# A change to a kernel

A Trainium2 kernel in Tile. Each change is traced through the code before it is run; then its result is given, and at the end why.

## The inputs

From the reference program:

~~~python
D_MODEL = 1024
BATCH = 1
SEQ = 512
DEPTH = 1
N_META = 16
BLOCK = 128
MLA_HEADS = 8
QK_NOPE = 64
QK_ROPE = 32
V_HEAD = 64
Q_LORA = 256
KV_LORA = 128
ROPE_THETA = 10000.0
MLA_WIDTH = MLA_HEADS * V_HEAD
CONV_CH = 512
CONV_K = 31
CONV_WIDTH = CONV_CH
MIX_WIDTH = MLA_WIDTH + CONV_WIDTH
IN_COLS = 2 * CONV_CH + Q_LORA + KV_LORA + QK_ROPE
N_KEYS = 128
N_EXPERTS = N_KEYS * N_KEYS
PEER_HEADS = 8
PEER_DK = 128
PEER_DK_HALF = PEER_DK // 2
PEER_TOPK = 16
PEER_CHUNK = 128
NORM_EPS = 1e-6
DEPTH_2 = 2
N_A_LAYERS = DEPTH_2 // 2
N_B_LAYERS = DEPTH_2 - N_A_LAYERS
CONV_WIDTH_2 = 3
FFN_HIDDEN = -(-8 * D_MODEL // (3 * 256)) * 256
N_HEADS = 16
N_KV_GROUPS = 4
HEADS_PER_GROUP = N_HEADS // N_KV_GROUPS
HEAD_DIM = 64
L_CMP = 32
D_CMP = 16
L_SLC = 64
N_SEL = 16
WINDOW = 512
CMP_HIDDEN = 256
Q_BLOCK = 64
N_KV_SETS = 6
RMS_EPS = 1e-5
NEG_INF = -1e30
FORCE_BONUS = 1e4
_drawn_inputs = setup_inputs
def setup_inputs(seed=0):
    out = dict(first_inputs(seed))
    for name, value in second_inputs(seed + 1).items():
        if name != "x":
            out[name + "_2"] = value
    return out
def setup_inputs(seed=0):
    import zlib
    import numpy as np
    out = dict(_drawn_inputs(seed))
    spreads = {}
    factors = {'g_q': 3.397,
     'b_conv_ln': 3.054,
     'g_out_attn': 3.25,
     'g_out_conv': 3.24,
     'g_ffn_norm': 7.147,
     'kv_norm_2': 8.0,
     'cmp_pe_k_2': 22.827,
     'cmp_pe_v_2': 60.604,
     'b_norm_2': 8.0,
     'f_norm_2': 3.506}
    for name, (base, spread) in spreads.items():
        noise = np.random.default_rng([zlib.crc32(name.encode()), seed]).standard_normal(out[name].shape)
        drawn = base * np.exp(spread * noise) if base else spread * noise
        out[name] = __import__('jax').numpy.asarray(drawn.astype(out[name].dtype))
    for name, factor in factors.items():
        out[name] = (out[name] * factor).astype(out[name].dtype)
    return out
~~~

## The kernel

This version passes the check below. Parts that the changes do not touch are left out, as marked.

~~~python
import math
from contextlib import ExitStack
import numpy as np
import concourse.bass as bass
import concourse.tile as tile
from concourse import mybir
F32 = mybir.dt.float32
F32R = mybir.dt.float32r
F16 = mybir.dt.float16
U32 = mybir.dt.uint32
AF = mybir.ActivationFunctionType
OP = mybir.AluOpType
AX = mybir.AxisListType
PSUM = bass.MemoryType.PSUM
D = 1024
T = 512
M0 = 16
TP = T + M0
HF = TP // 2
# ... lines 20 to 23 left out
def _cols_layout():
    pos = 0
    for name, n in (("g_mix", 8), ("g_ffn", 8), ("g_final", 8), ("a_norm", 8), ("kv_norm", 8), ("b_norm", 8),
                    ("f_norm0", 8), ("f_norm1", 8), ("final_norm", 8), ("g_q", 2), ("g_kv", 1), ("conv_b", 4),
                    ("g_ln", 4), ("b_ln", 4), ("g_oa", 4), ("g_oc", 4), ("conv_w", 124), ("a_conv", 24)):
        COLS[name] = (pos, n)
        pos += n
    return -(-(pos + 8) // 16) * 16 - 8
NCOL = _cols_layout()
# ... lines 33 to 39 stand in the diff
CN = 1
N0 = 20
N1 = 24
N2 = 31
N3 = 0
NDB = 1
# ... lines 46 to 52 stand in the diff
GB = 3
GU = 1
FE = (5, 10)
QG = 1
DC = ()
# ... lines 58 to 60 left out
GP_ = 2
# ... lines 62 to 73 left out
EP = (2, 3)
NN = ((0, 1), (2, 3), ())
NSAP = (("s", 1, 3), ("m", 1, 3), ("o", 1, 2))
HF_ = (5, 7)
HU = (0, 3)
# ... lines 79 to 85 stand in the diff
        self.pieces, self.la_load, self.la_split = pieces, la_load, la_split
        self.pos = self.nload = self.nsplit = 0
        self.r, self.hl, self.width = {}, {}, width
        self.on_pool = set()
    def pump(self, load_to, split_to):
# ... lines 91 to 98 left out
        while self.nsplit < min(split_to + 1, len(self.pieces)):
# ... lines 100 to 102 left out
            nc.scalar.copy(hi[:, :n], t[:, :n])
# ... lines 104 to 115 left out
    V, S, PE, GP = nc.vector, nc.scalar, nc.tensor, nc.gpsimd
# ... lines 117 to 120 left out
def _body(tc, nc, V, S, PE, GP, A, out, upto, tap, ctx):
    def pool(stack, name, bufs=1, **kw):
        if kw.get("space") != bass.MemoryType.DRAM:
# ... lines 124 to 128 left out
    xp = pool(ctx, "xp")
# ... lines 130 to 137 left out
    def psum_set(kind):
# ... lines 139 to 141 left out
        for tag, banks, bufs in PSUM_SETS[kind]:
            psums[tag] = (pool(pstack[0], f"ps_{kind}_{tag}", bufs, space=PSUM), banks)
    def bank(tag="m"):
        p, n = psums[tag]
        return p.tile([128, 512 * n], F32, name=tag)
    psum_set("gemm")
    pieces = []
    for f in range(6):
        pieces.append(A["w_in"][f])
    for p in (A["w_in"][6], A["w_uq"][0], A["w_in"][7], A["w_uq"][1], A["w_in"][8], A["w_in"][9], A["w_ukv"]):
        pieces.append(p)
    for f in range(10, 12):
        pieces.append(A["w_in"][f])
    on_pool = set()
    for d in range(8):
        if d in PW:
            on_pool.add(len(pieces))
        pieces.append(A["w_out"][d])
    for f in range(8):
        pieces.append(A["wq"][f])
    ahead = [c for c in range(128) if c % 8 < AHEAD + (c >= 128 - 8 * EXTRA)]
    runs = []
    for b in range(0, 128, RUN):
# ... lines 165 to 167 left out
        runs.append((fr[:m], sp_, fr[m:]))
    fresh = [c for f0, _, f1 in runs for c in f0 + f1]
    for n, c in enumerate(ahead + fresh):
        if n >= len(ahead) + PF or n < len(ahead) and n % 6 in PA:
            on_pool.add(len(pieces))
        pieces.append(A["u"][c])
    for f in range(24):
        pieces.append(A["a_w_in"][f])
    for d in range(8):
        pieces.append(A["a_w_out"][d])
    def ffn_pieces(i):
        for f in range(2 * NF):
            pieces.append(A["w_gu"][i, f])
        for d in range(8):
            for a, b in ((0, 8), (8, 16), (16, 22)):
                pieces.append(A["w_down"][i, d][:, a * 128:b * 128])
    ffn_pieces(0)
    for f in range(8):
        pieces.append(A["w_kv"][f])
    for q in range(4):
        pieces.append(A["w_kvv"][q])
    for f in (8, *range(8)):
        pieces.append(A["w_qg"][f])
    for d in range(8):
        pieces.append(A["w_o"][d])
# ... lines 193 to 203 left out
    ident = cst.tile([128, 128], F32, name="ident")
    nc.scalar.dma_start(ident, A["ident"])
# ... lines 206 to 209 left out
    def col(name, i=0):
        p, n = COLS[name]
        return cols[:, p + i:p + i + 1]
    def r32(ap):
        return ap.bitcast(F32)
    def split(hi, lo, src, g):
        if g is None:
            S.copy(hi, src)
            V.tensor_tensor(lo, src, r32(hi), op=OP.subtract)
        else:
            S.activation(hi, src, AF.Copy, scale=g)
            V.scalar_tensor_tensor(lo, src, g, r32(hi), op0=OP.mult, op1=OP.subtract)
    def mm3(ps, w, wc, xh, xl, first, last):
        wh, wl = w[0][:, wc:wc + 128], w[1][:, wc:wc + 128]
        PE.matmul(ps, lhsT=wh, rhs=xh, start=first, stop=False)
        PE.matmul(ps, lhsT=wh, rhs=xl, start=False, stop=False)
        PE.matmul(ps, lhsT=wl, rhs=xh, start=False, stop=last)
# ... lines 227 to 235 left out
        ps = bank()
# ... lines 237 to 243 left out
    class Norm:
# ... lines 245 to 247 left out
        def add(self, src, g=1.0, eng=None):
# ... lines 249 to 255 left out
        def blocks(self):
            return [(i, slice(i * 128, min(i * 128 + 128, self.n)), min(128, self.n - i * 128))
                    for i in range(-(-self.n // 128))]
        def rows_mm(self, ps=None):
            self.ps = bank() if ps is None else ps
            for i, sl, m in self.blocks():
                PE.matmul(self.ps[:m, i:i + 1], lhsT=self.acc[:, sl], rhs=ones[:, 0:1], start=True, stop=True)
        def rows_fin(self, dim, e):
# ... lines 264 to 266 left out
            parts = [(128, slice(0, 4))] + [(m, slice(i, i + 1)) for i, sl, m in self.blocks() if m < 128]
            for m, c in parts:
                S.activation(sd[:m, c], self.ps[:m, c], AF.Sqrt, bias=eps[:m, e:e + 1], scale=1.0 / dim)
            for m, c in parts:
                V.reciprocal(r[:m, c], sd[:m, c])
            return r
        def spread(self, r, name="rq", ps=None, own=None):
            ps = bank() if ps is None else ps
            dg = sm.tile([128, TP], F32, name="sq")
            for i, sl, m in self.blocks():
                V.tensor_scalar(dg[:m, sl], ident[:m, :m], r[:m, i:i + 1], None, op0=OP.mult)
            rb = (own or sm).tile([128, TP], F32, name=name, bufs=1)
            PE.matmul(ps[:, :T], lhsT=ones, rhs=dg[:, :T], start=True, stop=True)
            S.copy(rb[:, :T], ps[:, :T])
            if self.n > T:
# ... lines 282 to 284 left out
                S.copy(rb[:, T:], ps[:, :m])
# ... lines 286 to 289 left out
        def finish(self, dim, e, name="rB", own=None):
            return self.spread(self.rows(dim, e), name, own=own)
    def xtile(p, h="xh", l="xl", n=8, c=T, bufs=None):
        return p.tile([128, n, c], F32R, name=h, bufs=bufs), p.tile([128, n, c], F32R, name=l, bufs=bufs)
# ... lines 294 to 304 left out
    with ExitStack() as st:
        b1 = pool(st, "b1")
        wk = pool(st, "wk", 2)
# ... lines 308 to 314 left out
        vt.append(vm)
# ... lines 316 to 319 left out
        xh, xl = xtile(xp, c=TP)
        nrm = Norm(TP)
        ws.pump(0, 0)
        for k in range(8):
            split(xh[:, k], xl[:, k], hT[:, k], col("g_mix", k))
# ... lines 325 to 327 left out
        def gemm_tp(w, kc, x_h, x_l, c0=0, ps=None, ks=None):
            if ps is None:
                ps = bank("d")
            for k in ks or range(kc):
                wh, wl = (w[i][:, c0 + k * 128:c0 + k * 128 + 128] for i in range(2))
                for a in range(2):
                    o = ps[:, a * 512:a * 512 + HF]
                    sl = slice(a * HF, (a + 1) * HF)
                    PE.matmul(o, lhsT=wh, rhs=x_h[:, k, sl], start=k == 0, stop=False)
                    PE.matmul(o, lhsT=wh, rhs=x_l[:, k, sl], start=False, stop=False)
                    PE.matmul(o, lhsT=wl, rhs=x_h[:, k, sl], start=False, stop=k == kc - 1)
            return ps
        def glu_b(pb):
            tb = wk.tile([128, TP], F32, name="tb")
            V.tensor_tensor(h2(tb), halves(pb), h2(rB), op=OP.mult)
# ... lines 343 to 345 left out
        def glu_a(j, sg, pa):
            ta = wk.tile([128, TP], F32, name="tb")
            V.scalar_tensor_tensor(h2(ta), halves(pa), 0.5, h2(rB), op0=OP.mult, op1=OP.mult)
            V.scalar_tensor_tensor(cb[:, j, 14:], sg, 1.0, ta, op0=OP.add, op1=OP.mult)
        def conv_d(j, lo, hi):
            for i in range(lo, hi):
                w = col("conv_w", 31 * j + i)
                if i == lo and (lo == 0 or j in CB):
                    V.tensor_scalar(cacc[j], cb[:, j, i:i + T], w, col("conv_b", j), op0=OP.mult, op1=OP.add)
# ... lines 355 to 357 left out
        def conv_a(j, n):
            both = j in CB
            acc = wk.tile([128, T], F32, name="cva", bufs=1) if both else cacc[j]
            for i in range(n):
                w = col("conv_w", 31 * j + i)
                if i == 0:
                    S.activation(acc, cb[:, j, 0:T], AF.Identity, scale=w, bias=0.0 if both else col("conv_b", j))
# ... lines 365 to 372 left out
            if both:
                dq.append(join())
            elif n < 31:
                dq.append(conv_d(j, n, 31))
        def start_conv(j, n):
            if n:
                aq.append(conv_a(j, n))
            if j in CB or not n:
                dq.append(conv_d(j, n, 31))
# ... lines 382 to 401 left out
        def conv_norm():
# ... lines 403 to 430 left out
            for j in range(4):
                S.activation(cacc[j], cacc[j], AF.Silu, bias=col("b_ln", j), scale=col("g_ln", j))
                split(xmh[:, j], xml[:, j], cacc[j], col("g_oc", j))
# ... lines 434 to 437 left out
            rc.append(nl)
# ... lines 439 to 445 left out
        rB = nrm.finish(D, 0)
        cq = wka.tile([128, 2, T], F32, name="cq")
        nq = Norm(T)
        for j in range(2):
# ... lines 450 to 457 left out
            V.tensor_tensor(cq[:, j], ps, rB[:, M0:], op=OP.mult)
            nq.add(cq[:, j])
        ps = gemm_tp(get(), 8, xh, xl)
        nq.rows_mm()
        ckv = wka.tile([128, TP], F32, name="ckv")
        V.tensor_tensor(h2(ckv), halves(ps), h2(rB), op=OP.mult)
# ... lines 464 to 466 left out
        ps = gemm_tp(get(), 8, xh, xl)
        rq = nq.spread(rq)
        rkv = nkv.finish(128, 0, "rkv", wka)
        cqh, cql = xtile(wka, "cqh", "cql", 2)
        for j in range(2):
            V.scalar_tensor_tensor(cq[:, j], cq[:, j], col("g_q", j), rq, op0=OP.mult, op1=OP.mult)
            split(cqh[:, j], cql[:, j], cq[:, j], None)
        krf = wk.tile([64, TP], F32, name="tb")
        V.tensor_tensor(h2(krf), halves(ps)[:64], h2(rB)[:64], op=OP.mult)
        pb = gemm_tp(get(), 8, xh, xl)
        V.scalar_tensor_tensor(ckv, ckv, col("g_kv"), rkv, op0=OP.mult, op1=OP.mult)
        kvh, kvl = xtile(wka, "kvh", "kvl", 1, TP)
        split(kvh[:, 0], kvl[:, 0], ckv, None)
# ... lines 480 to 483 left out
        V.tensor_tensor(kr1, kr1, kr2, op=OP.add)
        sg = glu_b(pb)
        for a in range(0, 8, 2):
            V.tensor_copy(kh[64:96, a:a + 2], kr1[:, None].to_broadcast([32, 2, TP]))
# ... lines 488 to 512 left out
        for c in range(4):
            ps = gemm_tp(w, 1, kvh, kvl, c * 128)
            S.copy(h2(kh[0:64, 2 * c]), halves(ps)[0:64])
            V.tensor_copy(h2(kh[0:64, 2 * c + 1]), halves(ps)[64:128])
        for b in range(4):
            ps = bank()
            sl = slice(b * 128, b * 128 + 128)
            PE.matmul(ps, lhsT=kvh[:, 0, sl], rhs=w[0][:, 512:], start=True, stop=False)
            PE.matmul(ps, lhsT=kvh[:, 0, sl], rhs=w[1][:, 512:], start=False, stop=False)
            PE.matmul(ps, lhsT=kvl[:, 0, sl], rhs=w[0][:, 512:], start=False, stop=True)
            (V.tensor_copy if b % 2 else S.copy)(vt[b], ps)
        ps = bank()
        PE.matmul(ps[:M0], lhsT=ckv[:, T:], rhs=w[2][:, 512:], start=True, stop=True)
        S.copy(vm, ps[:M0])
# ... lines 527 to 531 left out
        PO = [sum(NK[:i]) for i in range(4)]
        QT = [512, 512, 384, 256, 128]
        TO = [sum(QT[:j]) for j in range(5)]
        Pb = [wkb.tile([128, sum(NK)], F32, name=f"P{z}") for z in range(3)]
        Tb = [wkb.tile([128, sum(QT)], F32, name=f"PT{z}") for z in range(2)]
# ... lines 537 to 560 left out
        def at_s(h):
            P = Pb[h % 3]
# ... lines 563 to 566 left out
            for i in range(4):
                q = qh(h)[:96, i * 128:(i + 1) * 128]
                L = M0 + 128 * (i + 1)
                if i < 3:
                    PE.matmul(views[i], lhsT=q, rhs=kh[:, h, :L], start=True, stop=True)
# ... lines 572 to 575 left out
            for i in range(4):
                L = M0 + 128 * (i + 1)
                x = P[:, PO[i]:PO[i] + L]
                m0 = sm4[:, 0, i:i + 1]
                if i < 3:
                    V.tensor_tensor_reduce(x, in0=views[i], in1=tri[:, TP - L:], scale=1.0, scalar=3.0e38,
                                           op0=OP.add, op1=OP.min, accum_out=m0)
                else:
                    V.tensor_tensor_reduce(x[:, :M0], in0=sA[:, 416:432], in1=tri[:, :M0], scale=1.0, scalar=3.0e38,
                                           op0=OP.add, op1=OP.min, accum_out=m0)
                    V.tensor_tensor_reduce(x[:, M0:], in0=sD, in1=tri[:, M0:], scale=1.0, scalar=m0,
                                           op0=OP.add, op1=OP.min, accum_out=m0)
                S.activation(x, x, AF.Exp, bias=sm4[:, 0, i:i + 1], scale=-1.0, accum_out=sm4[:, 1, i:i + 1])
                yield
        def at_n(h, ii):
            P, sm4 = Pb[h % 3], sms[h]
            if 0 in ii:
                V.reciprocal(sm4[:, 2], sm4[:, 1])
            for i in ii:
                x = P[:, PO[i]:PO[i] + M0 + 128 * (i + 1)]
                V.tensor_scalar(x, x, sm4[:, 2, i:i + 1], None, op0=OP.mult)
        def at_t(h, b):
            P, PT = Pb[h % 3], Tb[h % 4]
# ... lines 599 to 601 left out
            for j in blocks:
                n = 128 if j < 4 else M0
                for i in range(max(j - 1, 0), 4):
                    PE.transpose(pt[:n, c:c + 128], P[:, PO[i] + 128 * j:PO[i] + 128 * j + n], ident)
                    c += 128
            n = QT[blocks[0]]
            (V.tensor_copy if b in MC else S.copy)(PT[:, TO[b]:TO[b] + n], pt[:, :n])
            if b == 3:
                S.copy(PT[:M0, TO[4]:TO[4] + 128], pt[:M0, n:n + 128])
        def at_o(h, js):
# ... lines 612 to 619 left out
            if js[-1] == 4:
                na.add(ob[c])
                z = zt(c, F32R)
                XM.append((z[:, 0], z[:, 1]))
                split(*XM[c], ob[c], col("g_oa", c))
        more, done = rest(), None
        for k in range(12):
            if k == 2:
                done = next(more, 1)
                psum_set("mlb")
                xc.append(xp.tile([128, 2, 4, T], F32R, name="xh"))
                tx = xp.tile([128, 2, sum(QT)], F32, name="xl")
# ... lines 632 to 634 left out
            for b in range(4):
# ... lines 636 to 648 left out
                if done == 1 and not (aq or dq):
                    cq_.append(conv_norm())
# ... lines 651 to 653 left out
        if done == 1:
            tick(100, 100)
            cq_.append(conv_norm())
# ... lines 657 to 667 left out
    H = [hT[:, k, M0:] for k in range(8)]
    def dump():
        for k in range(8):
            nc.sync.dma_start(out[k * 128:(k + 1) * 128, :], H[k])
    if upto <= 0:
        return dump()
    with ExitStack() as st:
        with st0 as st1:
            with ExitStack() as st2:
                xq = pool(st2, "xq")
                kbd = xq.tile([128, 8, 256], F32, name="kbd")
                nc.gpsimd.dma_start(kbd, A["keys"])
                xgh, xgl = xtile(xq, "xgh", "xgl")
                def product(X, n, rname, step, evac, il, ir):
                    todo, rb, pss = [], None, {}
                    def part(d, ks):
# ... lines 684 to 687 left out
                        for k in ks:
                            mm3(pss[d], pss["w"], (d % 2) * 512 + k * 128, *X[k], k == 0, k == 3)
                    def done(e):
                        step()
                        t = xq.tile([128, T], F32, name="tn", bufs=2)
                        V.tensor_tensor(t, pss[e], rb, op=OP.mult)
                        V.tensor_tensor(H[e], t, H[e], op=OP.add)
# ... lines 695 to 711 left out
                product(XM, na, "rB", cstep, lambda d: None, *IL[0])
# ... lines 713 to 715 left out
                def low(d):
                    V.scalar_tensor_tensor(xgl[:, d], H[d], col("g_ffn", d), r32(xgh[:, d]), op0=OP.mult, op1=OP.subtract)
                def enter_p(d):
                    S.activation(xgh[:, d], H[d], AF.Copy, scale=col("g_ffn", d))
                    if d:
                        low(d - 1)
                    nrm.add(H[d], eng=GP if d < P2 else V)
                    if d == 7:
                        low(7)
# ... lines 725 to 733 stand in the diff
                r4 = rB = None
                prev = None
                sS = []
                def scores(h, qT):
                    if h == 0:
# ... lines 739 to 742 left out
                        PE.matmul(ps[:, i * 256:(i + 1) * 256], lhsT=qT[:, i * 128:(i + 1) * 128],
                                  rhs=kbd[:, h], start=True, stop=True)
                    for i in range(4):
                        S.activation(sS[2 * i + h // 4][:, h % 4].rearrange("p a n -> p (a n)"), ps[:, i * 256:(i + 1) * 256],
                                     AF.Copy, scale=r4[:, i:i + 1])
# ... lines 748 to 757 stand in the diff
                    qT = xq.tile([128, T], F32, name="qT", bufs=2)
                    S.copy(qT, ps)
                    if h == 0:
                        r4 = nrm.rows(D, 0)
                    elif h == 1:
                        rB = nrm.spread(r4, "rB")
                    if prev is not None:
                        scores(*prev)
                    prev = (h, qT)
                    for k in ((), (0, 1))[h] if h < 2 else (h,):
                        norm_x(k)
                scores(*prev)
                dup = gx.tile([128, len(GROUPS), 128], F32, name="dup")
                xt = []
# ... lines 772 to 778 stand in the diff
                    S.copy(xt[a], ps)
            ig = pool(st1, "ig")
            wk = pool(st1, "wk2", 2)
            iop = ig.tile([128, 128, 2], F16, name="iop")
            nc.gpsimd.dma_start(iop, A["iop"])
            dr = pool(ctx, "dr", 1, space=bass.MemoryType.DRAM)
            gd = dr.tile([NSB, 128, 128, SUB], F32, name="gd")
            ad = {c: dr.tile([128, TD], F32, name=f"ad{c}") for c in ahead}
            def u_chunk(c, p, bufs=3):
                w = ws.get()
                ps = bank()[:, :TD]
                mm_late(ps, w, 0, [xnh[:, k, :TD] for k in range(8)], [xnl[:, k, :TD] for k in range(8)])
# ... lines 791 to 820 stand in the diff
                    t0, m, P = groups[a]
# ... lines 822 to 847 stand in the diff
                    if gat and next(gat[0], 1):
                        gat.pop(0)
            def top16(chains):
                for dv, di, src, tmp in chains:
                    V.max(dv[:, 0:8], src)
# ... lines 853 to 861 left out
            def rank(i, heads):
                if 0 in heads:
                    rk[i] = (wk.tile([128, 8, 2, 16], F32, name="sv", bufs=1),
                             wk.tile([128, 8, 2, 16], U32, name="si", bufs=1),
                             wk.tile([128, 8, 16], F32, name="ts", bufs=1),
                             wk.tile([128, 8, 16], U32, name="tp", bufs=1))
                sv, si, ts, tp = rk[i]
                for h in heads:
                    ch = []
                    for u in range(4):
                        tmp = wk.tile([128, 128], F32, name="tmp", bufs=4)
                        ch.append((sv[:, h + u // 2, u % 2], si[:, h + u // 2, u % 2],
# ... lines 874 to 879 left out
                    for u in range(2):
                        c = wk.tile([128, 112], F32, name="cand", bufs=2)
                        s0, s1 = sv[:, h + u, 0], sv[:, h + u, 1]
                        V.tensor_tensor(c[:, 0:64].rearrange("p (a b) -> p a b", a=4),
                                        s0[:, 0:4, None].to_broadcast([128, 4, 16]),
                                        s1[:, None, :].to_broadcast([128, 4, 16]), op=OP.add)
                        V.tensor_tensor(c[:, 64:112].rearrange("p (a b) -> p a b", a=12),
                                        s0[:, 4:16, None].to_broadcast([128, 12, 4]),
                                        s1[:, None, 0:4].to_broadcast([128, 12, 4]), op=OP.add)
                        tmp = wk.tile([128, 128], F32, name="tmp", bufs=4)
                        ch.append((ts[:, h + u], tp[:, h + u], c, tmp[:, :112]))
                    top16(ch)
                    yield 3.0
            def decode(i):
                sv, si, ts, tp = rk.pop(i)
                tpf = tp.rearrange("p h k -> p (h k)")
                ii = wk.tile([128, 8, 128], U32, name="ol")[:, :4]
# ... lines 897 to 906 left out
                V.tensor_tensor(fl[:, 2:4], fl[:, 2:4], fl[:, 4, None].to_broadcast([128, 2, 128]), op=OP.mult)
# ... lines 908 to 910 left out
                V.tensor_tensor(ge, ts, ts[:, :, 0:1].to_broadcast([128, 8, 16]), op=OP.subtract)
                yield 2.2
                S.activation(ge, ge, AF.Exp)
                for p in range(2):
                    sif = wk.tile([128, 16, 8, 2], F16, name="sif", bufs=1)
                    S.copy(sif, si[:, :, p].rearrange("p h a -> p a h")[:, :, :, None]
                           .to_broadcast([128, 16, 8, 2]))
                    eq = wk.tile([128, 16, 128], F16, name="o0", bufs=1)
                    V.tensor_tensor(eq.rearrange("p a (n t) -> p a n t", t=2),
                                    fl[:, p].rearrange("p (n t) -> p n t", t=2)[:, None]
                                    .to_broadcast([128, 16, 64, 2]),
                                    iop[:, 0:16, None, :].to_broadcast([128, 16, 64, 2]), op=OP.is_equal)
                    yield 1.3
                    e = eq.rearrange("p a (h k t) -> p (a h) k t", h=8, t=2)
                    V.tensor_tensor(e, e, sif.rearrange("p a h t -> p (a h) t")[:, :, None, :]
                                    .to_broadcast([128, 128, 8, 2]), op=OP.mult)
# ... lines 927 to 931 left out
                gs = wk.tile([128, 2, 8], F32, name="gs", bufs=1)
                V.tensor_reduce(gs[:, 0], ge, op=OP.add, axis=AX.X)
                V.reciprocal(gs[:, 1], gs[:, 0])
                V.tensor_tensor(ge, ge, gs[:, 1, :, None].to_broadcast([128, 8, 16]), op=OP.mult)
                yield 1.0
# ... lines 937 to 943 stand in the diff
                    gat.append(gathered())
                    gstep()
                    if i * 8 >= NSB:
                        return
                pt = bank()
                for p in range(3):
                    PE.transpose(pt[:, p * 128:(p + 1) * 128], id01[:, p], ident)
                tk = wk.tile([128, 4, 128], F16, name="tk")
                S.copy(tk[:, 0:2].rearrange("p a n -> p (a n)"), pt[:, 0:256])
# ... lines 953 to 956 left out
            def onehots(tk, s):
                def bc(r):
                    return tk[:, r, s * SUB:(s + 1) * SUB].rearrange("p (b t) -> p b t", t=2)[:, :, None, :] \
                        .to_broadcast([128, SUB // 2, 128, 2])
                ib = iop[:, None].to_broadcast([128, SUB // 2, 128, 2])
                o1 = wk.tile([128, SUB // 2, 128, 2], F16, name="o1")
                o0 = wk.tile([128, SUB // 2, 128, 2], F16, name="o0", bufs=1)
                oh = wk.tile([128, SUB // 2, 128, 2], F16, name="oh")
                ol = wk.tile([128, SUB // 2, 128, 2], F16, name="ol")
                V.tensor_tensor(o1, ib, bc(1), op=OP.is_equal)
                yield 1.3
                V.tensor_tensor(o0, ib, bc(0), op=OP.is_equal)
                yield 1.8
                V.tensor_tensor(oh, o0, bc(2), op=OP.mult)
                yield 1.8
                V.tensor_tensor(ol, o0, bc(3), op=OP.mult)
                yield 1.8
                return o1, oh, ol
            def build_g(i, s, o1, oh, ol):
                stg = wk.tile([128, 128, SUB], F32, name="stg")
                for q in range(SUB // 4):
                    ps = bank()
                    for t in range(4):
                        tt = 4 * q + t
                        l = o1[:, tt // 2, :, tt % 2]
# ... lines 982 to 987 left out
            def routing():
# ... lines 989 to 991 left out
                for n, i in enumerate(tiles):
# ... lines 993 to 997 left out
                    for s in range(min(8, NSB - 8 * i)):
                        a = yield from onehots(tk, s)
                        late.append((i, s) + a)
# ... lines 1001 to 1008 left out
            for c in ahead:
                a = u_chunk(c, wk)
                nc.scalar.dma_start(ad[c], a)
                budget = min(budget, 0.0) + BUD
# ... lines 1013 to 1026 left out
        vs_ = pool(st, "vs", 4)
        order = [f0 + sp_ + f1 for f0, sp_, f1 in runs]
        order[0] = runs[0][0] + runs[0][2] + runs[0][1]
        vst = Stream(nc, vs_, "vr", vs_, "vh", "vl", [A["vr"][c * 128:c * 128 + 128, h * 512:h * 512 + 512] for o in order for h in range(2) for c in o],
                     3, 2, 512)
        gt, aw, nw = {}, {}, {}
# ... lines 1033 to 1040 stand in the diff
            aw[c] = pk.tile([128, TD], F32, name="act", bufs=6)
            nc.sync.dma_start(aw[c], ad[c])
        def w_prod(c):
            r = c // RUN
            a = aw[c]
            V.tensor_tensor(a.rearrange("p (b t) -> p b t", t=SUB), a.rearrange("p (b t) -> p b t", t=SUB),
                            gt[r][:, :, c % RUN, :], op=OP.mult)
        def w_split(c):
            a = aw.pop(c)
            hi = pk.tile([128, TD], F32R, name="wth", bufs=RUN + 2)
            lo = pk.tile([128, TD], F32R, name="wtl", bufs=RUN + 2)
            split(hi, lo, a, None)
# ... lines 1053 to 1056 left out
        def v_pass(r, h, steps, after=None):
            acc = [bank("d") for _ in range(2)]
            for j, c in enumerate(order[r]):
                w = vst.get()
                for d in range(4):
                    mm3(acc[d // 2][:, (d % 2) * 512:(d % 2) * 512 + TD], w, d * 128, nw[c][0], nw[c][1],
# ... lines 1063 to 1065 left out
                if j in GV:
# ... lines 1067 to 1071 left out
            for d in range(2):
                k = 4 * h + 2 * d
                V.tensor_tensor(hT[:, k:k + 2, M0:M0 + TD], acc[d].rearrange("p (a t) -> p a t", a=2)[:, :, :TD],
                                hT[:, k:k + 2, M0:M0 + TD], op=OP.add)
# ... lines 1076 to 1078 left out
        def enter(ks):
            if ks[0] == 0:
                st9["n"] = Norm(T), Norm(T)
                st9["x"] = xtile(xp)
                gfa = sm.tile([128, 16], F32, name="gfa", bufs=1)[:, :8]
                V.tensor_tensor(gfa, cols[:, slice(COLS["g_final"][0], COLS["g_final"][0] + 8)],
                                cols[:, slice(COLS["a_norm"][0], COLS["a_norm"][0] + 8)], op=OP.mult)
                st9["g"] = gfa
            for k in ks:
                split(st9["x"][0][:, k], st9["x"][1][:, k], H[k], st9["g"][:, k:k + 1])
            for k in ks:
                st9["n"][0].add(H[k])
                st9["n"][1].add(H[k], col("g_final", k))
        def skew(seq, ahead_):
            st_ = {}
            for j, c in enumerate(seq):
                if c is not None:
                    st_.setdefault(j - ahead_, []).insert(0, (w_prod, c))
                    st_.setdefault(j - ahead_ + 1, []).append((w_split, c))
# ... lines 1098 to 1117 left out
        for j, c in enumerate(sp_[6 - nf:]):
            steps0.setdefault(j, []).append((load_a, c))
        for r in range(len(runs)):
# ... lines 1121 to 1123 left out
            else:
                steps0.setdefault(LG, []).append((load_g, 1))
# ... lines 1126 to 1131 left out
            for j, c in enumerate(sp_):
                steps.setdefault(max(0, len(f0) + j - 2), []).append((load_a, c))
# ... lines 1134 to 1145 left out
    with ExitStack() as st:
        la = pool(st, "la")
        wk = pool(st, "wk3", 2)
# ... lines 1149 to 1158 left out
        yh, yl = xtile(la, "yh", "yl")
        R = None
        for j in range(8):
            ps = prod()
            if R is None:
# ... lines 1164 to 1173 left out
                R = n2.spread(t[:, 3], "rB", bank("d"))
# ... lines 1175 to 1177 left out
                first.append(gemm(ws.get(), xh, xl))
# ... lines 1179 to 1185 left out
            V.tensor_scalar(u, cv[:, 0:T], col("a_conv", 3 * j), None, op0=OP.mult)
            for i in (1, 2):
                V.scalar_tensor_tensor(u, cv[:, i:i + T], col("a_conv", 3 * j + i), u, op0=OP.mult, op1=OP.add)
# ... lines 1189 to 1192 left out
            split(yh[:, j], yl[:, j], y, None)
            V.scalar_tensor_tensor(H[j], H[j], col("g_final", j), r1, op0=OP.mult, op1=OP.mult)
        nrm = Norm(T)
        for d in range(8):
            ps = gemm(ws.get(), yh, yl)
            V.tensor_tensor(H[d], ps, H[d], op=OP.add)
            if d == 0:
                xh, xl = xtile(xp)
            split(xh[:, d], xl[:, d], H[d], col("f_norm0", d))
            nrm.add(H[d])
    if upto <= 3:
        return dump()
    def ffn(xh, xl, nrm, after, ends=None):
        with ExitStack() as st:
            fp = pool(st, "fp")
            wk = pool(st, "wkf", 2)
            ah, al = xtile(fp, "ah", "al", NF)
            pn = gemm(ws.get(), xh, xl)
            r = nrm.rows(D, 1)
            for f in range(NF):
                ps, pu = pn, gemm(ws.get(), xh, xl)
                if f == 0:
                    rB = nrm.spread(r, "rB")
# ... lines 1216 to 1218 left out
                V.tensor_tensor(t, ps, rB[:, :T], op=OP.mult)
                S.activation(t, t, AF.Silu)
                V.tensor_tensor(t, t, rB[:, :T], op=OP.mult)
                a = wk.tile([128, T], F32, name="fa")
                V.tensor_tensor(a, pu, t, op=OP.mult)
                split(ah[:, f], al[:, f], a, None)
            for d in range(8):
                if d == 7 and ends is not None:
                    pss = [bank() for _ in range(2)]
                    w = [ws.get()]
                    def part(z, fs):
                        for f in fs:
                            sl = slice(z * 256, z * 256 + 256)
                            mm3(pss[z][:, :256], w[f // 8], f % 8 * 128, ah[:, f, sl], al[:, f, sl], f == 0, f == NF - 1)
# ... lines 1233 to 1245 left out
                    for _ in range(3):
# ... lines 1247 to 1253 left out
                V.tensor_tensor(H[d], ps, H[d], op=OP.add)
                after(d)
    st8 = {}
    def after0(d):
        if d == 0:
            st8["n"] = Norm(T)
            st8["x"] = xtile(xp)
        split(st8["x"][0][:, d], st8["x"][1][:, d], H[d], col("kv_norm", d))
        st8["n"].add(H[d])
# ... lines 1263 to 1265 left out
    with ExitStack() as stB:
# ... lines 1267 to 1281 left out
        def cmp_a(g, x):
            for _ in cmp_s(g, x):
                pass
            return x.rearrange("p h n -> p (h n)")
        def cmp_s(g, x):
# ... lines 1287 to 1296 left out
            V.tensor_reduce(mn[:, 0], x, op=OP.min, axis=AX.X)
            yield
            V.tensor_tensor(x, x, mn[:, 0, :, None].to_broadcast([128, 16, 32]), op=OP.subtract)
# ... lines 1300 to 1302 left out
            V.tensor_reduce(mn[:, 1], x, op=OP.add, axis=AX.X)
# ... lines 1304 to 1309 left out
            V.tensor_tensor(x, x, mn[:, 2, :, None].to_broadcast([128, 16, 32]), op=OP.mult)
        def cmp_b(g, xf):
            pt = bank()
            for i in range(4):
                PE.transpose(pt[:, i * 128:(i + 1) * 128], xf[:, i * 128:(i + 1) * 128], ident)
            S.copy(PTc[:, g], pt)
        qs, bt = {}, {}
        def head(h):
# ... lines 1318 to 1320 left out
            (GP.tensor_copy if QG else S.copy)(q[hi0:hi0 + 64], src)
# ... lines 1322 to 1326 left out
        with ExitStack() as stC:
            with ExitStack() as stD:
# ... lines 1329 to 1335 left out
                def w1_load():
                    if w1s:
                        w1t.append(dp.tile([128, 1024], F32, name="w1t", bufs=5))
                        nc.gpsimd.dma_start(w1t[-1], A["w1"][w1s.pop(0)])
                for _ in range(5):
# ... lines 1341 to 1343 left out
                for f in range(8):
# ... lines 1345 to 1347 left out
                    if f == 0:
                        rB = nrm.spread(r4, "rB")
                    kf = dp.tile([128, T], F32, name="kf", bufs=2)
                    V.tensor_tensor(kf, ps, rB[:, :T], op=OP.mult)
# ... lines 1352 to 1368 left out
                for q in range(4):
                    w = ws.get()
                    for i in range(4):
                        o = pv[i // 2][:, (i % 2) * 512:(i % 2) * 512 + 512]
                        for kk in range(2):
                            k = 2 * q + kk
                            sl = slice(i * 128, (i + 1) * 128)
# ... lines 1376 to 1435 left out
        with ExitStack() as stC:
# ... lines 1437 to 1443 left out
            Tb.append([sm.tile([128, TP], F32, name="sq") for _ in range(2)] + [pb[:, 3840:], pa[:, 3840:3968]])
# ... lines 1445 to 1447 left out
            def at_s(u):
                h, s = unit(u)
                sg = 4 * s + h // 4
                P = Pb[u % 3]
# ... lines 1452 to 1454 left out
                for i in range(4):
# ... lines 1456 to 1469 left out
                    for e in ((0, 1) if i == 1 else (i,)):
                        L = 128 * (e + 1)
# ... lines 1472 to 1475 left out
                        S.activation(x, y, AF.Exp, bias=sm4[:, 0, e:e + 1], scale=-1.0,
                                     accum_out=sm4[:, 1, e:e + 1])
# ... lines 1478 to 1487 left out
            def at_t(u, b):
                P, PT = Pb[u % 3], Tb[u % 4]
# ... lines 1490 to 1501 left out
            def at_o(u, js):
# ... lines 1503 to 1508 left out
                for j in js:
                    for z in range(2):
                        PT = Tb[(u + z) % 4]
# ... lines 1512 to 1556 left out
        S.activation(H[d], H[d], AF.Copy, scale=col("final_norm", d))
    outd = out.rearrange("(d p) t -> p d t", p=128)
    def ends(z, ps):
        n = st8["n"]
        sl = slice(z * 256, z * 256 + 256)
# ... lines 1562 to 1565 left out
        S.activation(h, h, AF.Copy, scale=col("final_norm", 7))
# ... lines 1567 to 1593 left out
    I = {k: np.asarray(v) for k, v in I.items()}
# ... lines 1595 to 1708 left out
~~~

## The check

Each version is built for the chip and then run in the instruction-level simulator with its race detector on. The run must end, and the outputs must be finite and agree with the reference within bounds. A version can fail by a data race, a semaphore race, a deadlock, NaN or inf, wrong values, a read of memory that it has not written, or a refusal by the build. The simulator fills memory that was never written with NaN and refuses most reads of bytes that still belong to an earlier tile. Tile gives a tile its slot at its first write; tiles of one tag take their slots in the order in which the code first writes them, while other ready work may be reordered; a deadlock over slots is found when the kernel is built.

## Change 1, to the kernel above

~~~diff
--- before.py
+++ after.py
@@ -33,7 +33,7 @@
 AHEAD = 5
 EXTRA = 4
 PRE = 2
-BUD = 5.0
+BUD = 4.9
 NA = 4
 NB = 1
 ND = 2
@@ -46,7 +46,7 @@
 NB_ = 0
 RUN = 8
 SUB = 16
-GROUPS = ((64, 2), (32, 4))
+GROUPS = ((64, 2), (32, 4), (16, 8))
 TD = T - sum(n for n, _ in GROUPS)
 NSB = TD // SUB
 GR = (0, 3)
@@ -79,7 +79,7 @@
 OJ = (((), (0,), ()), ((1,), (), (2, 3)))
 PF = 5
 PA = tuple(range(6))
-GV = (1, 2, 4, 6)
+GV = (1, 2, 4, 5, 7)
 class Stream:
     def __init__(self, nc, raw, rtag, split, htag, ltag, pieces, la_load, la_split, width=1024):
         self.nc, self.raw, self.rtag, self.sp, self.htag, self.ltag = nc, raw, rtag, split, htag, ltag
@@ -725,9 +725,9 @@
                 product(XC, rc[0], "rq", lambda: None, enter_p, *IL[1])
                 if upto <= 1:
                     return dump()
-                xnh, xnl = xtile(xp)
+                xnh, xnl = xtile(xp, c=TD)
                 gx = pool(st, "gx", side="right")
-                xg = xq.tile([128, len(GROUPS), 8, 128], F32, name="xg")
+                xg = xq.tile([128, 2, 8, 128], F32, name="xg")
                 groups = []
                 for n, P in GROUPS:
                     groups.append((T - n if not groups else groups[-1][0] - n, n, P))
@@ -748,10 +748,11 @@
                 def norm_x(k):
                     tn = xq.tile([128, T], F32, name="tn", bufs=2)
                     V.scalar_tensor_tensor(tn, H[k], col("g_ffn", k), rB[:, :T], op0=OP.mult, op1=OP.mult)
-                    split(xnh[:, k], xnl[:, k], tn, None)
+                    split(xnh[:, k], xnl[:, k], tn[:, :TD], None)
                     for a, (t0, n, P) in enumerate(groups):
-                        V.tensor_copy(xg[:, a, k].rearrange("p (b t) -> p b t", b=P),
-                                      tn[:, None, t0:t0 + n].to_broadcast([128, P, n]))
+                        if a < 2:
+                            V.tensor_copy(xg[:, a, k].rearrange("p (b t) -> p b t", b=P),
+                                          tn[:, None, t0:t0 + n].to_broadcast([128, P, n]))
                 for h in range(8):
                     w = ws.get()
                     ps = gemm(w, xgh, xgl)
@@ -772,7 +773,9 @@
                 for a, (t0, n, P) in enumerate(groups):
                     V.tensor_copy(dup[:, a].rearrange("p (b t) -> p b t", b=P),
                                   ident[:, None, t0 - 384:t0 - 384 + n].to_broadcast([128, P, n]))
-                    xt.append(gx.tile([128, 1024], F32, name="xt", bufs=len(GROUPS)))
+                    if a == 2:
+                        break
+                    xt.append(gx.tile([128, 1024], F32, name="xt", bufs=2))
                     ps = bank("d")
                     for k in range(8):
                         PE.transpose(ps[:, k * 128:(k + 1) * 128], xg[:, a, k], ident)
@@ -791,30 +794,58 @@
                 a = p.tile([128, TD], F32, name="act", bufs=bufs)
                 S.activation(a, ps, AF.Gelu)
                 return a
-            gix = gx.tile([128, len(GROUPS), 64], U32, name="gix")
-            gga = gx.tile([128, len(GROUPS), 64], F32, name="gga")
-            gdt = gx.tile([128, len(GROUPS), 64], F32, name="gdt")
+            def parts(name, dt, sizes):
+                t = gx.tile([128, sum(sizes)], dt, name=name)
+                return [t[:, sum(sizes[:a]):sum(sizes[:a + 1])] for a in range(len(sizes))]
+            gix = parts("gix", U32, [128 // P for _, _, P in groups])
+            gga = parts("gga", F32, [128 // P for _, _, P in groups])
+            gdt = parts("gdt", F32, [128 // P for _, _, P in groups])
             def pick(eg):
                 for a, (t0, n, P) in enumerate(groups):
                     ps = bank()
                     PE.matmul(ps[:, :256], lhsT=dup[:, a], rhs=eg.rearrange("p a n -> p (a n)"), start=True, stop=True)
                     m = 128 // P
+                    if n % 32:
+                        x = wk.tile([128, 2, P, m], F32, name="o0", bufs=1)
+                        V.tensor_tensor(x, ps[:, :256].rearrange("p (z b j) -> p z b j", z=2, b=P),
+                                        own[:, None, :, None].to_broadcast([128, 2, P, m]), op=OP.mult)
+                        for b in range(1, P):
+                            V.tensor_tensor(x[:, :, 0], x[:, :, 0], x[:, :, b], op=OP.add)
+                        V.tensor_copy(gix[a], x[:, 0, 0])
+                        V.tensor_copy(gga[a], x[:, 1, 0])
+                        continue
                     for b in range(P):
                         r = slice(b * n, b * n + n)
-                        V.tensor_copy(gix[r, a, :m], ps[r, b * m:b * m + m])
-                        V.tensor_copy(gga[r, a, :m], ps[r, 128 + b * m:128 + b * m + m])
+                        V.tensor_copy(gix[a][r], ps[r, b * m:b * m + m])
+                        V.tensor_copy(gga[a][r], ps[r, 128 + b * m:128 + b * m + m])
             def gathered():
                 todo = [(a, v, j) for a, (t0, m, P) in enumerate(groups) for v in (0, 1) for j in range(128 // P)]
                 tiles = []
                 def load(a, v, j):
                     g = gx.tile([128, 1024], F32, name="row", bufs=GB)
                     GP.indirect_dma_start(out=g, out_offset=None, in_=A["vr" if v else "ur"],
-                                          in_offset=bass.IndirectOffsetOnAxis(ap=gix[:, a, j:j + 1], axis=0))
+                                          in_offset=bass.IndirectOffsetOnAxis(ap=gix[a][:, j:j + 1], axis=0))
                     tiles.append(g)
+                def late_x(a):
+                    t0, m, P = groups[a]
+                    xs = gx.tile([128, 8, 128], F32, name="row", bufs=GB)
+                    for k in range(8):
+                        V.scalar_tensor_tensor(xs[:, k].rearrange("p (b t) -> p b t", b=P),
+                                               H[k][:, None, t0:t0 + m].to_broadcast([128, P, m]), col("g_ffn", k),
+                                               rB[:, None, t0:t0 + m].to_broadcast([128, P, m]),
+                                               op0=OP.mult, op1=OP.mult)
+                    xt.append(gx.tile([128, 1024], F32, name="xt", bufs=2))
+                    for z in range(2):
+                        ps = bank()
+                        for k in range(4):
+                            PE.transpose(ps[:, k * 128:(k + 1) * 128], xs[:, 4 * z + k], ident)
+                        S.copy(xt[a][:, 512 * z:512 * z + 512], ps)
                 for t in todo[:GB - 1]:
                     load(*t)
                 yield
                 for n, (a, v, j) in enumerate(todo):
+                    if len(xt) == a:
+                        late_x(a)
                     if n + GB - 1 < len(todo):
                         load(*todo[n + GB - 1])
                     g = tiles.pop(0)
@@ -822,26 +853,28 @@
                     L = 128 // P
                     if not v:
                         V.scalar_tensor_tensor(g, g, 1.0, xt[a], op0=OP.mult, op1=OP.mult,
-                                               accum_out=gdt[:, a, j:j + 1])
+                                               accum_out=gdt[a][:, j:j + 1])
                         if j == L - 1:
-                            S.activation(gdt[:, a, :L], gdt[:, a, :L], AF.Gelu)
-                            V.tensor_tensor(gdt[:, a, :L], gdt[:, a, :L], gga[:, a, :L], op=OP.mult)
+                            S.activation(gdt[a], gdt[a], AF.Gelu)
+                            V.tensor_tensor(gdt[a], gdt[a], gga[a], op=OP.mult)
                     elif j == 0:
-                        gac[a] = gx.tile([128, 1024], F32, name="xt", bufs=len(GROUPS))
-                        V.tensor_scalar(gac[a], g, gdt[:, a, 0:1], None, op0=OP.mult)
+                        gac[a] = gx.tile([128, 1024], F32, name="xt", bufs=2)
+                        V.tensor_scalar(gac[a], g, gdt[a][:, 0:1], None, op0=OP.mult)
                     else:
-                        V.scalar_tensor_tensor(gac[a], g, gdt[:, a, j:j + 1], gac[a], op0=OP.mult, op1=OP.add)
+                        V.scalar_tensor_tensor(gac[a], g, gdt[a][:, j:j + 1], gac[a], op0=OP.mult, op1=OP.add)
                     yield
                     if v and j == L - 1:
                         ps = bank()
                         for k in range(8):
                             PE.matmul(ps[:, k * m:(k + 1) * m], lhsT=gac[a][:, k * 128:(k + 1) * 128],
-                                      rhs=fold[:, a, :m], start=True, stop=True)
+                                      rhs=fold[a], start=True, stop=True)
                         h = hT[:, :, M0 + t0:M0 + t0 + m]
                         V.tensor_tensor(h, ps[:, :8 * m].rearrange("p (k t) -> p k t", k=8), h, op=OP.add)
-            fold = gx.tile([128, len(GROUPS), 64], F32, name="fold")
+            fold = parts("fold", F32, [n for _, n, P in groups])
             for a, (t0, n, P) in enumerate(groups):
-                V.tensor_reduce(fold[:, a, :n], ident.rearrange("p (b t) -> p t b", b=P), op=OP.add, axis=AX.X)
+                V.tensor_reduce(fold[a], ident.rearrange("p (b t) -> p t b", b=P), op=OP.add, axis=AX.X)
+            own = gx.tile([128, 8], F32, name="own")
+            V.tensor_reduce(own, ident.rearrange("p (b t) -> p b t", b=8), op=OP.add, axis=AX.X)
             gat, gac = [], {}
             def gstep(n=1):
                 for _ in range(n):
@@ -937,7 +970,7 @@
                 return id01
             def turn(i, id01):
                 if i == 3:
-                    eg = wk.tile([128, 2, 128], F32, name="eg", bufs=1)
+                    eg = wk.tile([128, 8, 128], F32, name="o1")[:, :2]
                     V.scalar_tensor_tensor(eg[:, 0], id01[:, 0], 128.0, id01[:, 1], op0=OP.mult, op1=OP.add)
                     V.tensor_copy(eg[:, 1], id01[:, 2])
                     pick(eg)
@@ -1033,8 +1066,9 @@
         def load_g(r):
             if r < len(runs):
                 gt[r] = pk.tile([128, NSB, RUN, SUB], F32, name="gt", bufs=2)
-                for b in range(0, NSB, NSB // GP_):
-                    sl = slice(b, b + NSB // GP_)
+                m = -(-NSB // GP_)
+                for b in range(0, NSB, m):
+                    sl = slice(b, min(b + m, NSB))
                     nc.gpsimd.dma_start(gt[r][:, sl].rearrange("p b i t -> p b (i t)"),
                                         gd[sl, :, RUN * r:RUN * (r + 1)].rearrange("b p i t -> p b (i t)"))
         def load_a(c):
~~~

### Trace

1. Inventory, in diff order.
- BUD 5.0→4.9: pacing of the routing generator.
- GROUPS gains (16, 8): TD 416→400, NSB 26→25.
- GV gains one position, now five.
- xnh/xnl get width TD; xg is fixed at 2 groups.
- norm_x splits only `:TD` and fills xg for a<2.
- dup is built for three groups; xt is transposed early for two, with bufs=2.
- gix/gga/gdt/fold become column parts of one tile each.
- pick has a masked branch using `own` and a tile of tag "o0".
- late_x is new: tags "row" and "xt", and bank().
- eg moves to tag "o1".
- load_g has uneven pieces.

2. Token ranges. groups: (448,64,2), (416,32,4), (400,16,8); TD = 512-112 = 400. Together 0..399 and 400..511 cover all 512 once. NSB = 25 and 25*16 = 400, no remainder. Routing tile 3 gives `range(min(8, NSB - 8 * i))` = min(8,1) = 1 sub-block, tokens 384..399. `if i * 8 >= NSB` is 24>=25, false, so that sub-block is built.

3. load_g: m = 13, b = 0 and 13, slices 0:13 and 13:25. All 25 blocks of gt are written. The old expression would have used 12 and reached 36; the min closes that. w_prod views `a` as 25x16 and gt[r][:, :, c%8, :] as 25x16. v_pass writes columns of width 400 at 0 and 512 of a 1024 tile: one PSUM bank each.

4. xnh width: does any reader go past 400? Printed, u_chunk reads `xnh[:, k, :TD]`. split writes hi and lo of 400 from `tn[:, :TD]`, so shapes agree. Tail tokens now live in tn, xg, or late_x.

5. dup for a=2: `ident[:, None, 16:32]` broadcast to 8 copies. dup[p, b*16+t] = 1 where p = 16+t, so out row b*16+t holds eg of token 400+t. The break comes after this copy, so dup[:, 2] is written before pick reads it.

6. pick, a=2: m = 16, n%32 = 16, so the masked branch. ps row p has 128 indices then 128 gates; view z=2, b=8, j=16. Row p = b*16+t needs block b. own[p,b] is the sum of ident over 16 columns, 1 exactly when p//16 = b. For p = 37, own picks b = 2, entries 32..47. x keeps that block; the adds for b=1..7 gather it into x[:, :, 0], adding exact zeros. Indices stay below 16384, exact in fp32; the copy casts to U32. Operands: one PSUM input and one SBUF input on VectorE, three free dims. Full-partition ops avoid a start partition of 16. own is written before the generators run, though its text follows pick's definition. Groups 0 and 1 still start at multiples of 64 or 32.

7. "o0" slot: x is 2*8*16*4 = 1024 B, against 8*128*2*2 = 4096 B for o0. Its one slot was last used by decode's eq or a onehots o0, whose readers were already emitted; x's readers are emitted within pick. No wait on later code arises.

8. "o1" slot for eg: 8*128*4 = 4096 B, the same as o1. Two slots exist and `late` keeps o1 tiles for build_g. Could eg wait on an o1 whose reader depends on eg? eg's readers are pick's matmuls. The order of `tiles` and the emptying of `late` are left out. If tile 3 is first, late is empty. Even otherwise, build_g of an older o1 does not read eg or anything picked, so the printed data makes no cycle.

9. Column parts: gix sizes 64, 32, 16, sum 112; a=2 covers 96..111. `gix[a][:, j:j+1]` for j<16 stays inside. pick fills all m columns of every row: for a=0, b=0,1 covers rows 0..127; for a=1, four times 32. gdt[a] is fully written by accum_out before Gelu at j == L-1. fold[2] has 16 columns, fold[p,t] = 1 where p%16 = t; matmul outputs are k*16..k*16+15 in 128 columns.

10. gathered: todo = 128+64+32 = 224. At n=0, len(xt)=2, a=0: no late_x. At n=128, a=1: none. At n=192, a=2: late_x, once. At that point rows 192 and 193 are loaded in two "row" slots; row 191's slot has had its last reader emitted. xs takes it (8*128*4 = 4096 B, equal). Then load of 194 needs a slot: xs's transposes are already emitted, or row 192's consumer, which does not depend on load 194. No cycle.

11. "xt" with two slots: the first-write order is xt0, xt1, gac0, gac1, xt2, gac2. gac0 can use xt0's slot after n=63. gac1 has xt1 or gac0 free. Group 1's fold is emitted when the generator resumes after n=191, before n=192's late_x. gac2 comes at n=208, where xt2's last read was n=207. Clean.

12. late_x values: xs = H * g_ffn * rB, the same expression as norm_x. Is H at 400..415 still the old value? v_pass adds only to `M0:M0 + TD`, tokens below 400; groups 0 and 1 add at 448.. and 416... Only group 2 adds there, after n=223. rB: tag "rB" in sm, bufs=1; the next printed "rB" tile is n2.spread in the following stage, so the bytes survive and the name is not rebound in the printed lines between. xs columns b*16+t transpose to rows b*16+t, matching gix rows. Two banks of 512 fp32 are filled by four transposes each and copied into both halves of xt[2]. Both SBUF inputs start at partition 0, so the hang condition on input quadrants, in the Trainium skill's VectorE page, does not apply.

13. Is the generator exhausted before enter reads H? 32 steps were added. GV gains one slot per half pass: 16 runs times 2 = 32 if all are active. The surrounding lines (1067-1071, and any final drain) are left out; the count matches exactly under that reading. BUD only moves emission points.

14. Space: gx gains dup +512 B, loses 64 B four times, and gains own of 32 B: about +288 B. wk2 loses eg's 1024 B. gt loses 2*512 B, act 64 B per buffer. Only the xq stage grows, by that small amount; its total cannot be formed. DRAM gd shrinks with NSB consistently.

15. Weighing: no printed fault was found. The riskiest new access is late_x's delayed read of H and rB for tokens 400..415; `hT[:, k:k + 2, M0:M0 + TD]` with TD = 400 and the "rB" tag's next use one stage later close it. What remains are unseen lines: the gather drain, `late` handling, and space in the xq stage. The forecast is a pass.

Verdict before the run: it passes the check (chance of passing: 79 in 100).

### Result

The version passed the check. It also gave the right result on a Trainium2 chip.

## Why change 1 passed

A near version deadlocked:

~~~text
DeadlockException: Deadlock detected!
Tile vr_14880 (needed by I-14881, InstDMACopy from kernel.py::96) is waiting for a slot of tag 'vr' (without tag= or offset=, a tile's tag is its name) of pool 'vs' (bufs=4); all of that tag's slots are held by vr_14707, vr_14816, vr_14834, vr_14857.
Tile row_14783 (needed by I-14784, InstTensorScalarPtr from kernel.py::841) is waiting for a slot of tag 'row' (without tag= or offset=, a tile's tag is its name) of pool 'gx' (bufs=3); all of that tag's slots are held by row_14679, row_14729, row_14779.
If the tiles on a line above must be live at the same time, raise bufs= for their tag or give some of them another tag.
[cut]
~~~

From that version to this one:

~~~diff
--- before.py
+++ after.py
@@ -827,8 +827,24 @@
                                           in_offset=bass.IndirectOffsetOnAxis(ap=gix[a][:, j:j + 1], axis=0))
                     tiles.append(g)
+                def late_x(a):
+                    t0, m, P = groups[a]
+                    xs = gx.tile([128, 8, 128], F32, name="row", bufs=GB)
+                    for k in range(8):
+                        V.scalar_tensor_tensor(xs[:, k].rearrange("p (b t) -> p b t", b=P),
+                                               H[k][:, None, t0:t0 + m].to_broadcast([128, P, m]), col("g_ffn", k),
+                                               rB[:, None, t0:t0 + m].to_broadcast([128, P, m]),
+                                               op0=OP.mult, op1=OP.mult)
+                    xt.append(gx.tile([128, 1024], F32, name="xt", bufs=2))
+                    for z in range(2):
+                        ps = bank()
+                        for k in range(4):
+                            PE.transpose(ps[:, k * 128:(k + 1) * 128], xs[:, 4 * z + k], ident)
+                        S.copy(xt[a][:, 512 * z:512 * z + 512], ps)
                 for t in todo[:GB - 1]:
                     load(*t)
                 yield
                 for n, (a, v, j) in enumerate(todo):
+                    if len(xt) == a:
+                        late_x(a)
                     if n + GB - 1 < len(todo):
                         load(*todo[n + GB - 1])
@@ -836,17 +852,4 @@
                     t0, m, P = groups[a]
                     L = 128 // P
-                    if len(xt) == a:
-                        xs = gx.tile([128, 8, 128], F32, name="row", bufs=GB)
-                        for k in range(8):
-                            V.scalar_tensor_tensor(xs[:, k].rearrange("p (b t) -> p b t", b=P),
-                                                   H[k][:, None, t0:t0 + m].to_broadcast([128, P, m]), col("g_ffn", k),
-                                                   rB[:, None, t0:t0 + m].to_broadcast([128, P, m]),
-                                                   op0=OP.mult, op1=OP.mult)
-                        xt.append(gx.tile([128, 1024], F32, name="xt", bufs=2))
-                        for z in range(2):
-                            ps = bank()
-                            for k in range(4):
-                                PE.transpose(ps[:, k * 128:(k + 1) * 128], xs[:, 4 * z + k], ident)
-                            S.copy(xt[a][:, 512 * z:512 * z + 512], ps)
                     if not v:
                         V.scalar_tensor_tensor(g, g, 1.0, xt[a], op0=OP.mult, op1=OP.mult,
~~~

The tight place is tag "row" in `gathered`, with GB = 3 slots. At n = 192, the first trip of group 2, rows 192 and 193 are loaded and row 191 has had its last reader. `late_x(a)` now stands before `load(*todo[n + GB - 1])`, so `xs` takes the third slot. Its readers, the eight transposes, wait on neither the load nor row 192's product. They free it for row 194.

In the near version the load came first. Rows 192, 193 and 194 filled the three slots, then `xs` asked for a fourth. Row 192 is released by its `V.scalar_tensor_tensor(g, g, 1.0, xt[a], ...)`, which reads `xt[2]`, and that is made from `xs`: a cycle. The message shows it: row_14783, needed by an InstTensorScalarPtr, which fits the first product of `xs`, waits while row_14679, row_14729 and row_14779 hold all of "row". That these are rows 192 to 194 is likely; the message gives no indices. The vr_14880 line is likely a consequence, since `v_pass` work queues behind the stuck gather.

The deciding rule is the stated one that slots go out at first write, in code order within a tag.

The trace in hindsight. Step 10 decided it: it counted rows 192 and 193 live, gave `xs` row 191's slot and placed load 194 after the transposes. The near version's deadlock confirms that this order matters. The recounts hold: 224 trips, late_x at n = 192, gac2 at n = 208, 32 added trips against 16 × 2 added steps, 112 columns per parts tile, +288 B in gx. Step 15 ranked the delayed read of H and rB as riskiest, though the slot order of step 10 was the narrower margin. Steps 8, 13 and 14 rested on left-out lines: the tile order and `late`, the gather drain, and the space total. The pass settles those doubts for this version, and the chip run gave the right values.

To carry over. When a new temporary shares a tag with a prefetch ring, count the live slots at its first write. If the readers of all the live tiles that would hold the tag's slots need the temporary's result, the temporary must be written before the prefetch that fills the last slot, unless `bufs=` is raised for the tag or the temporary gets another tag, as the message puts it.
